# A change to a kernel

A Trainium2 kernel in raw Bass. Each change is traced through the code before it is run; then its result is given, and at the end why.

## The inputs

From the reference program:

~~~python
D_MODEL = 1024
BATCH = 1
SEQ = 512
DEPTH = 2
DEC_BATCH = 8
DEC_SEQ = 1
PAST_LEN = 512
PAGE_SIZE = 128
N_A_LAYERS = DEPTH // 2
N_B_LAYERS = DEPTH - N_A_LAYERS
SSM_EXPAND = 2
SSM_WIDTH = SSM_EXPAND * D_MODEL
SSM_GROUP = 16
SSM_GROUPS = SSM_WIDTH // SSM_GROUP
SSM_STATE = 64
SSM_CHUNK = 128
DT_MIN = 0.001
DT_MAX = 0.1
HEAD_DIM = 64
N_HEADS = D_MODEL // HEAD_DIM
ATTN_WIDTH = N_HEADS * HEAD_DIM
DILATION_GROUPS = ((128, 1), (512, 4), (2048, 16))
N_GROUPS = len(DILATION_GROUPS)
MAX_WINDOW = max(w for w, _ in DILATION_GROUPS)
ALIBI_MAX_EXP = 8.0
RMS_EPS = 1e-6
NEG_INF = -1e30
kernel_name = 'yoco_s5_dilated_alibi_step'
~~~

The reference program's inputs, by name, type and shape:

~~~text
x_prompt: float32 [1, 512, 1024]
x_sample: float32 [8, 1, 1024]
state_s5_re: float32 [1, 8, 128, 64]
state_s5_im: float32 [1, 8, 128, 64]
cache_kv: float32 [8, 512, 2, 16, 64]
a_norm_pre: float32 [1, 1024]
a_w_in: float32 [1, 1024, 4096]
a_lam_re: float32 [1, 128, 64]
a_lam_im: float32 [1, 128, 64]
a_log_dt: float32 [1, 128]
a_b_re: float32 [1, 128, 64, 16]
a_b_im: float32 [1, 128, 64, 16]
a_c_re: float32 [1, 128, 16, 64]
a_c_im: float32 [1, 128, 16, 64]
a_d: float32 [1, 2048]
a_w_glu: float32 [1, 2048, 4096]
a_b_glu: float32 [1, 4096]
a_w_out: float32 [1, 2048, 1024]
a_norm_post: float32 [1, 1024]
kv_norm: float32 [1024]
w_kv: float32 [1024, 2048]
b_norm_pre: float32 [1, 1024]
b_w_in: float32 [1, 1024, 4096]
b_w_out: float32 [1, 1024, 1024]
b_norm_post: float32 [1, 1024]
~~~

## The kernel

This version passes the check below. Parts that the changes do not touch are left out, as marked.

~~~python
import math
from contextlib import ExitStack
import concourse.bass as bass
from concourse import mybir
F32 = mybir.dt.float32
F32R = mybir.dt.float32r
ALU = mybir.AluOpType
ACT = mybir.ActivationFunctionType
AX_X = mybir.AxisListType.X
P = 128
D = 1024
DT = D // P
W2 = 2048
WT = W2 // P
SEQ = 512
NS = 8
# ... lines 17 to 47 left out
class Dense:
    def __init__(self, nc, mem, name, units, first):
        def sem(x):
            return nc.alloc_semaphore(f"{name}_{x}")
        self.nc = nc
        self.mem = mem
# ... lines 54 to 58 left out
        self.unit_read = sem("unit_read")
# ... lines 60 to 63 left out
    def split_hi(self, act, n, s, turn):
        act.wait_ge(self.landed[s], 16 * (turn + 1))
        act.wait_ge(self.unit_read, n + 1)
# ... lines 67 to 71 left out
    def start(self, pe):
        pe.sem_inc(self.unit_read, 2)
        for a in range(2):
            pe.sem_inc(self.acc_free[a], 1)
    def load_first(self, sp, before=None, total=0):
# ... lines 77 to 83 left out
    def split_hi_first(self, act, before=None, total=0):
        for n in range(2):
            act.wait_ge(self.landed[n], 16)
            if before:
                act.wait_ge(before.unit_read, total + n + 1)
            act.activation(self.mem.wh[n][:, :, :], self.mem.raw[n][:, :, :], ACT.Copy).then_inc(self.hi_ready, 1)
    def split_hi_next(self, act, n, before, total):
        act.wait_ge(self.landed[n], 16)
        act.wait_ge(before.unit_read, total + n + 1)
# ... lines 93 to 97 left out
    def wait_tile(self, eng, t):
        eng.wait_ge(self.unit_read, (t + 1) * self.units + 2)
# ... lines 100 to 102 left out
    def products(self, a, s, xh, xl, k0, first, last, wait_block=None):
        nc, mem = self.nc, self.mem
# ... lines 105 to 113 left out
        ins.then_inc(self.unit_read, 1)
    def first_tiles(self, pe, xh, xl, wait_block):
        nc, mem = self.nc, self.mem
# ... lines 117 to 119 left out
        for k in range(8):
            wait_block(k)
            for a in range(2):
# ... lines 123 to 126 left out
                if k == 7:
                    ins.then_inc(self.unit_read, 1)
# ... lines 129 to 157 left out
    mem = Memory(nc)
    o = 0
    mem.ident, o = mem.at("ident", [P, P], o)
    mem.ones, o = mem.at("ones", [P, P], o)
    mem.vec, o = mem.at("vec", [P, NVEC], o)
    mem.cst, o = mem.at("cst", [P, 8], o)
    o = 2048
    mem.xT, o = mem.at("xT", [P, DT, TOK], o)
    mem.acth_at = o
    mem.acth, o = mem.at("act_hi", [P, WT, TOK], o, F32R)
    mem.actl_at = o
    mem.actl, o = mem.at("act_lo", [P, WT, TOK], o, F32R)
    mem.ring_at = o
    mem.raw, mem.wh, mem.wl = [], [], []
# ... lines 172 to 179 left out
    mem.rest = o
    return mem
class Norm:
    def __init__(self, nc, mem, name, at):
        def sem(x):
            return nc.alloc_semaphore(f"{name}_{x}")
        self.nc, self.mem, self.name = nc, mem, name
# ... lines 187 to 222 left out
        mem = self.mem
# ... lines 224 to 237 left out
        mem = self.mem
# ... lines 239 to 265 left out
def intake(nc, mem, ten, dram):
    R = mem.rest
    mem.XH, o = mem.at("XH", [P, 2, NP, YC], R)
    xh_end = o
    mem.Ct, o = mem.at("Ct", [P, 2, NP, CH], o)
    mem.apow, o = mem.at("apow", [P, L + 1, 2, NP], o)
    mem.kts, o = mem.at("kernel_rows", [P, WT, 2 * P - CH], o)
    mem.p3_at = mem.scan_at = o
    mem.Bt, o = mem.at("Bt", [P, 2, NP, CH], o)
    mem.cb, o = mem.at("cb", [P, L, 2, NP], o)
    U = []
    mem.ux_at = o
# ... lines 278 to 286 left out
    mem.a8, o = mem.at("a8_matrix", [P, 2, 2, NP], o)
# ... lines 288 to 308 left out
    mem.Xs, a = mem.at("Xs", [P, 2, NP, NS], 2048)
    mem.C_early, a = mem.at("c_tab_early", [P, BP, 2, P], a)
    mem.so, a = mem.at("state_out", [P, 2, NS, NP], a)
    mem.srow = [mem.at(f"state_rows{z}", [NP, NS + 1, P], (8192, 2048)[z])[0] for z in range(2)]
# ... lines 313 to 330 left out
    dn = Dense(nc, mem, "u_proj", 1, [w[:, :, cols(n)] for n in range(2)])
    mem.z_proj = nxt = Dense(nc, mem, "z_proj", 1, [w[:, :, W2 + P * n:W2 + P * n + P] for n in range(2)])
    with ExitStack() as ctx:
        def sem(x):
            return nc.alloc_semaphore(f"intake_{x}")
# ... lines 336 to 346 left out
        mem.chunks_stored = chunks_stored = [sem("chunks_stored0"), sem("chunks_stored1")]
# ... lines 348 to 421 left out
        def _(act):
# ... lines 423 to 490 left out
            for i in range(2):
# ... lines 492 to 494 left out
                act.wait_ge(dn.unit_read, WT + i + 1)
# ... lines 496 to 805 left out
def gate_and_scan(nc, mem, ten, dram):
# ... lines 807 to 817 left out
    mem.terms, a = mem.at("couple_terms", [P, 2, 2, BP, NC // 2], a)
    mem.total, a = mem.at("couple_sum", [P, 2, BP, NC // 2], a)
    mem.final_at = a
    terms, total = mem.terms, mem.total
    a, mem.U_early = mem.actl_at + DT * TOK * 4, []
# ... lines 823 to 827 left out
    with ExitStack() as ctx:
        def sem(x):
            return nc.alloc_semaphore(f"scan_{x}")
        dn = mem.z_proj
# ... lines 832 to 906 left out
def outputs(nc, mem, ten, dram):
# ... lines 908 to 925 left out
    mem.glu = nxt = Dense(nc, mem, "glu", 2, [w_glu[:, 8 * n:8 * n + 8, W2:W2 + P] for n in range(2)])
# ... lines 927 to 931 left out
    with ExitStack() as ctx:
        def sem(x):
            return nc.alloc_semaphore(f"outputs_{x}")
        t_full, t_moved = sem("toeplitz_full"), sem("toeplitz_moved")
# ... lines 936 to 943 left out
        mem.states_stored = s_out
# ... lines 945 to 963 left out
        def _(pe):
            def toeplitz(m):
# ... lines 966 to 970 left out
                ins.then_inc(t_full, 1)
            def products(m):
                b, s = m // 2, m % 2
                if b >= 2:
                    pe.wait_ge(U_in[b % 2], 16 * (b // 2))
                if b >= 1:
                    pe.wait_ge(tab, b)
                pe.wait_ge(t_moved, m + 1)
                if m >= 2:
                    pe.wait_ge(y_moved, 2 * m - 2)
                for c in range(4):
                    for e in range(2):
                        g = 8 * s + 2 * c + e
                        nc.tensor.matmul(aux[2 * s + e][0:YC, P * c:P * c + P], U[b][:, g, :], T[b % 2][:, :, CH * g:CH * g + CH],
                                         start=c == 0, stop=False, skip_group_check=True)
                for c in range(4):
                    for z in range(2):
                        for e in range(2):
                            q = slice(64 * e, 64 * e + 64)
                            ins = nc.tensor.matmul(aux[2 * s + e][0:YC, P * c:P * c + P], mem.XH[q, z, 4 * m + c, :],
                                                   C8[b][q, 4 * s + c, z, :], start=False, stop=z == 1, skip_group_check=True)
                            if c == 3 and z == 1:
                                ins.then_inc(y_full, 1)
            def state_rows(r):
                pe.wait_ge(ended, r // 3 + 1)
                for i, at in enumerate((0, P, 1024 - P)):
                    z, n = divmod(3 * r + i, NS + 1)
                    nc.tensor.transpose(acc[1][0:NP, at:at + P],
                                        so[:, z, n - 1, :] if n else mem.XH[:, z, :, NC], mem.ident[:, :])
            def rows(m):
                pe.wait_ge(y_moved, 2 * m + 2)
                if m:
                    pe.wait_ge(gel, m)
                if m > 10:
                    pe.wait_ge(s_free, m - 10)
                if m >= 10:
                    state_rows(m - 10)
                nc.tensor.transpose(acc[1][:, 255 + SEQ:256 + TOK], Yt[m % 2][NC:C_LAST, 0, :], mem.ident[NC:C_LAST, NC:C_LAST])
                for j in range(L):
                    ins = nc.tensor.transpose(acc[1][:, 256 + NC * j:256 + NC * j + NC], Yt[m % 2][0:NC, j, :],
                                              mem.ident[0:NC, 0:NC])
                ins.then_inc(r_full, 1)
            toeplitz(0)
            for m in range(WT):
                if m + 1 < WT:
                    toeplitz(m + 1)
                products(m)
                if m:
                    rows(m - 1)
            rows(WT - 1)
            nxt.start(pe)
            nxt.early_tile(pe, mem.acth, mem.actl, lambda k: pe.wait_ge(lo_r, k + 3))
        @block.scalar
        def _(act):
            def copy_t(m):
                act.wait_ge(t_full, m + 1)
                if m >= 4:
                    act.wait_ge(y_full, 2 * m - 6)
                act.activation(T[m // 2 % 2][:, :, P * (m % 2):P * (m % 2) + P],
                               acc[0][:, :].rearrange("p (j k) -> p j k", j=L), ACT.Copy).then_inc(t_moved, 1)
            def copy_y(m):
                if m >= 2:
                    act.wait_ge(r_full, m - 1)
                for h in range(2):
                    act.wait_ge(y_full, 2 * m + h + 1)
                    act.activation(Yt[m % 2][:, :, :].rearrange("n j (c e o) -> n e j c o", e=2, o=CH)[:, h, :, :, :],
                                   aux[2 * (m % 2) + h][0:YC, :].rearrange("n (c j o) -> n j c o", c=4, j=L),
                                   ACT.Copy).then_inc(y_moved, 1)
            def gelu(m):
                act.wait_ge(r_full, m + 1)
                act.wait_ge(lo_r, m + 1)
                act.activation(yt[m % 2][:, :], columns(acc[1]), ACT.Gelu_apprx_tanh).then_inc(gel, 1)
                act.wait_ge(gel, m + 1)
                act.activation(mem.acth[:, m, :], yt[m % 2][:, :], ACT.Copy).then_inc(hi_r, 1)
            def copy_state_rows(r):
                act.wait_ge(r_full, r + 11)
                rows, at = srow[r // 3], 3 * (r % 3)
                act.activation(rows[:, at:at + 2, :],
                               acc[1][0:NP, 0:2 * P].rearrange("p (s m) -> p s m", m=P), ACT.Copy)
                act.activation(rows[:, at + 2, :], acc[1][0:NP, 1024 - P:1024], ACT.Copy).then_inc(s_free, 1)
            copy_t(0)
            for m in range(WT):
# ... lines 1053 to 1058 stand in the diff
                    copy_state_rows(m - 11)
            nxt.split_hi_first(act)
            gelu(WT - 1)
            copy_state_rows(WT - 11)
            nxt.split_hi(act, 2, 0, 1)
        @block.vector
        def _(v):
            v.sem_inc(lo_r, 2)
            v.sem_inc(mul, 1)
            def build(b):
                if b >= 3:
                    v.wait_ge(y_full, 4 * b - 4)
                c_table(mem, v, b, t1, t2, C8[b], mul, b - 1)
                v.sem_inc(tab, 1)
                if b == 1:
                    couple(mem, v, mem.a8, NB - 1, 0, 1, mem.terms, mem.total, chain, 0)
            count = [0]
            def link(ins):
                count[0] += 1
                ins.then_inc(fin, 1)
                v.wait_ge(fin, count[0])
            def final(z):
                hr, hi = (mem.XH[:, y, :, C_FIRST:C_LAST].rearrange("p c s -> p s c") for y in range(2))
                x, y, op = ((hr, hi, ALU.subtract), (hi, hr, ALU.add))[z]
                ar = mem.apow[:, 1, 0, :].unsqueeze(1).broadcast_to([P, NS, NP])
                ai = mem.apow[:, 1, 1, :].unsqueeze(1).broadcast_to([P, NS, NP])
                v.tensor_tensor(so[:, z, :, :], x, ar, ALU.mult)
                link(v.tensor_tensor(s2[:, :, :], y, ai, ALU.mult))
                link(v.tensor_tensor(so[:, z, :, :], so[:, z, :, :], s2[:, :, :], op))
                link(v.tensor_tensor(so[:, z, :, :], so[:, z, :, :], mem.Xs[:, z, :, :].rearrange("p c s -> p s c"), ALU.add))
                v.sem_inc(ended, 1)
            def low(m):
                v.wait_ge(hi_r, m + 1)
                v.tensor_tensor(mem.actl[:, m, :], yt[m % 2][:, :], mem.acth[:, m, :].bitcast(F32),
                                ALU.subtract).then_inc(lo_r, 1)
            build(1)
            for b in range(1, NB):
                low(2 * b - 2)
                if b + 1 < NB:
                    build(b + 1)
                if b in (5, 6):
                    final(b - 5)
                low(2 * b - 1)
            for m in range(WT - 2, WT):
                low(m)
def glu(nc, mem, ten, dram):
    o = mem.rest
    mem.yh, o = mem.at("y_hi", [P, WT, TOK], o, F32R)
    mem.yl, o = mem.at("y_lo", [P, WT, TOK], o, F32R)
    mem.glu_end = o
    sg, zt, yt = [], [], []
    for s in range(2):
        for name, l in (("sig", sg), ("z_in", zt), ("y_f32", yt)):
            t, o = mem.at(f"{name}{s}", [P, TOK], o)
            l.append(t)
    w = blocks(ten["a_w_glu"][0, :, :])
    with ExitStack() as ctx:
        def sem(x):
            return nc.alloc_semaphore(f"gate_{x}")
        dn = mem.glu
        w_out = blocks(ten["a_w_out"][0, :, :])
        mem.a_out = nxt = Dense(nc, mem, "a_out", 2, [w_out[:, 8 * n:8 * n + 8, 0:P] for n in range(2)])
        z_in = [sem("z_in0"), sem("z_in1")]
        gated, prod = sem("gated"), sem("product")
        hi_r, lo_r = sem("hi_ready"), sem("lo_ready")
        block = ctx.enter_context(nc.Block())
        @block.sync
        def _(sp):
            def tile(i, s, h, have=0):
                for a in range(have, 2):
                    for u in range(2):
                        at = bass.ds((i + WT) * P - a * W2, P)
                        dn.load(sp, 4 * i + 2 * a + u, u, w[:, 8 * u:8 * u + 8, at])
                sp.wait_ge(prod, i + 1)
                sp.dma_start(zt[s][:, :], dram["z"][cols(i), :]).then_inc(z_in[s], 16)
            sp.sem_inc(prod, 2)
            tile(0, 0, 0, 2)
            paired(sp, 1, WT, tile)
            nxt.load_first(sp, dn, 4 * WT)
            nxt.load_second(sp, [w_out[:, 8 * n:8 * n + 8, P:2 * P] for n in range(2)])
# ... lines 1139 to 1194 left out
def residual(nc, mem, name, dn, ten_w, units, xh, xl, gains, o_at, norm_at, natural=False, next_norm=None,
# ... lines 1196 to 1203 left out
    with ExitStack() as ctx:
        def sem(x):
            return nc.alloc_semaphore(f"{name}_{x}")
# ... lines 1207 to 1316 left out
    mem.kv_norm = Norm(nc, mem, "norm_kv", mem.glu_end + 6 * TOK * 4)
    wk = blocks(ten["w_kv"])
    mem.proj = Dense(nc, mem, "proj", 1, [wk[:, :, cols(n)] for n in range(2)])
    residual(nc, mem, "a_out", mem.a_out, ten["a_w_out"][0, :, :], 2, mem.yh, mem.yl, V_APOST, mem.acth_at, mem.glu_end,
             next_norm=mem.kv_norm, nxt=mem.proj, tokens=(ten["x_prompt"][0, :, :], ten["x_sample"][:, 0, :]))
BQ = 3 * DT
# ... lines 1323 to 1332 left out
def mixer(nc, mem, ten, dram):
# ... lines 1334 to 1339 left out
    vT, qT, S, PT = [], [], [], []
# ... lines 1341 to 1365 left out
    linv, o = mem.at("prob_scale", [P, 8], o)
    scT, o = mem.at("d_scoresT", [P, 3, NS, N_HEADS], o)
    rows, o = mem.at("sample_rows", [P, P], o)
    od, o = mem.at("d_out", [P, DT, NS], o)
    y_s, o = mem.at("gated_sample", [P, DT, NS], o)
    drow, o = mem.at("distance_row", [P, P + 1], o)
    scol, o = mem.at("slope_column", [P, 3], o)
    pick, o = mem.at("sequence_of_row", [P, NS], o)
    st, o = mem.at("d_stats", [P, 4], o)
    prod_at = o
    prod, o = mem.at("d_products", [P, 3, HALF, P], o)
    qrow, _ = mem.at("q_rows", [3 * NS, P], 1408)
    qb = [mem.at(f"q_spread{n}", [P, HALF, 3, P], at)[0]
          for n, at in enumerate((mem.actl_at, mem.actl_at + 3 * TOK * 4, q_at))]
    at, a = mem.at("k_rows0", [P, HALF, 2, P], mem.actl_at + 3 * TOK * 4 + 3 * HALF * P * 4)
    assert a <= mem.actl_at + DT * TOK * 4
    krow = [at, mem.at("k_rows1", [P, HALF, 2, P], vt_at)[0]]
    V = []
    half = 4096
    for n, at in enumerate([x + half * i for i in range(4) for x in (mem.rest, k_end, k_end + 4 * half)] +
                           [s_at, s_at + half, q_at, q_at + half]):
        V.append(mem.at(f"v_rows{n}", [P, D], at)[0])
    a = q_at + 2 * half
    qkz, a = mem.at("qk_new", [P, 3, P], a)
    sc, a = mem.at("d_scores", [P, KEYS], a)
    PTd, a = mem.at("d_probsT", [P, 2, P + 16], a)
    assert a <= s_at
    vnew, a = mem.at("v_new", [NS, D], pt_at)
    diag, a = mem.at("p_new_diagonal", [P, P], a)
    pnew, a = mem.at("p_new", [NS, P + 16], a)
    joined = [mem.at("d_joined0", [P, D], a)[0], mem.at("d_joined1", [P, D], vt_at)[0]]
    assert a + half <= pt_at + 2 * 4 * 3 * P * 4
    raw_at = [near_at, mem.ring_at, mem.ring_at + half, mem.ring_at + 4 * half]
    high_at = [prod_at, mem.ring_at + 2 * half, mem.ring_at + 3 * half, mem.ring_at + 5 * half]
    for at in (mem.acth_at, mem.actl_at):
        for i in range(2):
            raw_at.append(at + DT * TOK * 4 + 2 * half * i)
            high_at.append(at + DT * TOK * 4 + 2 * half * i + half)
    mem.wh.append(mem.at("w_hi2", [P, 8, P], s_at, F32R)[0])
    mem.wl.append(mem.at("w_lo2", [P, 8, P], s_at + half, F32R)[0])
    wo = [mem.at(f"w_out{k}", [P, D], raw_at[k])[0] for k in range(DT)]
    wol = [mem.at(f"w_out_lo{k}", [P, D], raw_at[k], F32R)[0] for k in range(DT)]
    woh = [mem.at(f"w_out_hi{k}", [P, D], high_at[k], F32R)[0] for k in range(DT)]
    xr, a = mem.at("x_rows", [P, 5, D], mem.rest)
    prow = []
    for s in range(2):
        t, a = mem.at(f"y_part{s}", [P, D], a)
        prow.append(t)
    grow, a = mem.at("gain_rows", [P, D], a)
    ysq, a = mem.at("y_squares", [P, D], a)
    ysum, a = mem.at("y_sums", [P, 8], a)
    yroot, a = mem.at("y_roots", [P, 8], a)
    yrstd, a = mem.at("y_rstd", [P, 8], a)
    assert a <= r_end
    ot, _ = mem.at("attn_out", [P, DT, TOK], mem.acth_at)
    kR, _ = mem.at("k_residue", [P, DT, TOK], mem.acth_at)
    zb, _ = mem.at("zb", [P, DT, TOK], mem.actl_at)
    mem.ylo, _ = mem.at("o_lo", [P, DT, TOK], mem.acth_at, F32R)
    mem.yhi, _ = mem.at("o_hi", [P, DT, TOK], mem.actl_at, F32R)
    acc, aux = mem.acc, mem.aux
    bank = [acc[1][:, 0:512], acc[1][:, 512:1024]]
    const = ten["constants"]
    cache = ten["cache_kv"].rearrange("s t z h d -> s t z (h d)")
    wk, wb = blocks(ten["w_kv"]), blocks(ten["b_w_in"][0, :, :])
    token = [0, P, 2 * P, 3 * P, TOK - P]
    order = [0, 1, 2, 4, 3]
    home = [acc[0], acc[1], mem.pair[1], acc[0], acc[1]]
    def weights(t):
        if t < 2 * DT:
            return wk[:, :, cols(t)]
        if t < 2 * DT + BQ:
            f, g = divmod(t - 2 * DT, 3)
            return wb[:, :, cols(DT * g + f)]
        return wb[:, :, cols(BQ + t - 2 * DT - BQ)]
    Q0, Z0 = 2 * DT, 2 * DT + BQ
    def slot_of(t, i):
        return SLOTS * (t - Q0) + i
    def turned_at(t):
        if t < 2:
            return ()
# ... lines 1446 to 1451 stand in the diff
        for u in range(8):
            unit_at[9 * (f + 1) + u] = 8 * f + u
    slot_for = {n: s for s, n in unit_at.items()}
    last_slot = slot_for[UNITS - 1] + LAG + 2
    def acc_of(t):
        f = t - Z0
        if f < 4:
            return 0, DT + 1 + t - Q0
        return (f + 1) % 2, (DT + 1 + BQ + 4 if f % 2 else DT + 1) + (f - 4) // 2
    def unit(n):
        f, r, h = n // 8, n // 2 % 4, n % 2
        return f, h, r, slice(HD * h, HD * h + HD)
    with ExitStack() as ctx:
        def sem(x):
            return nc.alloc_semaphore(f"mix_{x}")
        dn, nm = mem.proj, mem.kv_norm
        kv_ready, t_full, t_moved = sem("kv_ready"), sem("rows_transposed"), sem("rows_moved")
        kv_out, tab_in, kr_ready = sem("kv_stored"), sem("tables_in"), sem("k_residue_ready")
        q_ready, z_raw, z_ready = sem("q_ready"), sem("z_raw"), sem("z_ready")
        s_full, biased, minned = sem("scores"), sem("biased"), sem("row_min")
        exped, scaled, summed = sem("exped"), sem("scaled"), sem("prob_sum")
        p_full, p_moved = sem("probs_transposed"), sem("probs_moved")
        o_full, o_moved = sem("out_full"), sem("out_moved")
        gated, y_hi, y_lo = sem("gated"), sem("y_hi"), sem("y_lo")
        smp_full, smp_moved, new_kv = sem("sample_rows"), sem("sample_rows_moved"), sem("new_kv_stored")
        d_in, qb_in = [sem("d_rows_in0"), sem("d_rows_in1")], [sem("q_spread0"), sem("q_spread1")]
        qr_full, qr_moved, qr_out = sem("q_rows_full"), sem("q_rows_moved"), sem("q_rows_stored")
        multiplied, scored, zeroed, qk = sem("d_multiplied"), sem("d_scored"), sem("q_sample_zeroed"), sem("qk_new")
        c_in, v_in, vn_in = sem("d_constants_in"), [sem(f"v_in{s}") for s in range(NS)], sem("v_new_in")
        d_full, d_min, d_exp, d_norm = sem("d_scores"), sem("d_max"), sem("d_exped"), sem("d_normed")
        dp_full, dp_moved, dp_new = sem("d_probs"), sem("d_probs_moved"), sem("d_new_moved")
        dv_full, dv_moved, do_full = sem("d_values"), sem("d_values_moved"), sem("d_out_full")
        ys_ready, ys_hi, ys_lo = sem("y_sample"), sem("y_sample_hi"), sem("y_sample_lo")
        dve = sem("dve_chain")
        wo_in = [sem(f"w_out_in{k}") for k in range(DT)]
        wo_hi, wo_lo, wo_lo_v = sem("w_out_hi"), sem("w_out_lo_pool"), sem("w_out_lo_dve")
        xr_full, xr_moved, g_in = sem("x_rows_full"), sem("x_rows_moved"), sem("gain_rows_in")
        r_full, r_squared, r_rooted, r_read = sem("y_rows_full"), sem("y_squared"), sem("y_rooted"), sem("y_rows_read")
        r_scaled, r_ready, r_stored = sem("y_scaled"), sem("y_ready"), sem("y_stored")
        block = ctx.enter_context(nc.Block())
        @block.sync
        def _(sp):
            def store_k():
                sp.wait_ge(t_moved, DT)
                out = ten["p_kv"][0, :, 0, :, :].rearrange("(b t) h d -> b t (h d)", b=4)
                for b in range(4):
                    sp.dma_start(out[b], knat[:, b, :]).then_inc(kv_out, 16)
            def store_v():
                sp.wait_ge(t_moved, 3 * DT)
                out = ten["p_kv"][0, :, 1, :, :].rearrange("(b t) (f e) d -> b t f (e d)", b=4, f=DT)
                for b in range(4):
                    sp.dma_start(out[b], vnat[:, :, b, :]).then_inc(kv_out, 16)
            def tables():
                sp.wait_ge(nm.act_lo, 2 * DT)
                sp.dma_start(near[:, :, :], const[:, 0:1024].rearrange("p (r k) -> p r k", r=4)).then_inc(tab_in, 16)
                sp.dma_start(far[:, :, :], const[:, 1024:1280].rearrange("p (g k) -> p g k", g=2)).then_inc(tab_in, 16)
                sp.dma_start(slope[:, :], const[:, 1280:1328]).then_inc(tab_in, 16)
            def store_new_kv(f):
                sp.wait_ge(smp_moved, 1)
                out = ten["s_kv"][:, SEQ - 1, :, :, :].rearrange("s z h d -> z s (h d)")
                for z in range(2):
                    at = NS * (DT * z + f)
                    sp.dma_start(out[z, :, cols(f)], rows[at:at + NS, :]).then_inc(new_kv, 16)
# ... lines 1515 to 1521 stand in the diff
                    sp.dma_start(krow[i][:, :, z, :],
                                 cache[s:s + 4, at, 0, cols(f)].rearrange("s t x -> t s x")).then_inc(d_in[i], 16)
            def store_q(f):
                sp.wait_ge(qr_moved, f + 1)
                sp.dma_start(dram["q"][f, :, :], qrow[:, :]).then_inc(qr_out, 16)
            def spread_q(f):
                sp.wait_ge(qr_out, 16 * f + 16)
                for h in range(2):
                    if f:
                        sp.wait_ge(scored, 6 * f - 3 + 3 * h)
                    to = qb[spread_at(2 * f + h)]
                    sp.dma_start(to[:, :, :, :], dram["q"][f:f + 1, 3 * HALF * h:3 * HALF * h + 3 * HALF, :]
                                 .rearrange("o (s g) d -> o s g d", g=3).broadcast_to([P, HALF, 3, P])
                                 ).then_inc(qb_in[h], 16)
            def v_rows(n):
                s, z = divmod(n, 2)
                at = slice(0, SEQ - 3, 4) if z else slice(SEQ - P, SEQ)
                sp.dma_start(V[n][:, :], cache[s, at, 1, :]).then_inc(v_in[s], 16)
            def small_tables():
                sp.dma_start(drow[:, 0:P], const[:, 1328:1328 + P]).then_inc(c_in, 16)
                sp.dma_start(scol[:, :], const[:, 1328 + P:1331 + P]).then_inc(c_in, 16)
                sp.dma_start(pick[:, :], const[:, 1331 + P:1331 + P + NS]).then_inc(c_in, 16)
            v_at = {Q0 + 14 + 6 * f: f for f in range(3)}
            rows_at = {Q0 + 6 + 3 * f: f for f in range(DT)}
            for t in range(2, TILES):
                dn.load(sp, t, t % 2, weights(t))
                if t == 12:
                    store_k()
# ... lines 1550 to 1557 stand in the diff
                    store_new_kv(t - Q0 - 8)
                if t in rows_at:
                    store_q(rows_at[t])
                    if rows_at[t]:
                        decode_rows(2 * rows_at[t])
                if t - 1 in rows_at:
                    f = rows_at[t - 1]
                    if f == DT - 1:
                        sp.wait_ge(s_full, 8 * (DT - 1))
                    spread_q(f)
                    if f:
                        decode_rows(2 * f + 1)
                if t in v_at:
                    f = v_at[t]
                    sp.wait_ge(kv_out, 16 * 8)
                    sp.wait_ge(o_full, 2 * f + 2)
                    for n in range(3 * f, 3 * f + 3):
                        v_rows(n)
            sp.wait_ge(o_full, DT)
            sp.wait_ge(new_kv, 16 * 2 * DT)
            sp.dma_start(vnew[:, :], ten["s_kv"][:, SEQ - 1, 1, :, :].rearrange("s h d -> s (h d)")).then_inc(vn_in, 16)
            for n in range(9, 12):
                v_rows(n)
            def load_out(k):
                sp.dma_start(wo[k][:, :], ten["b_w_out"][0, P * k:P * k + P, :]).then_inc(wo_in[k], 16)
            def store_rows(n):
                i, at = order.index(n), token[n]
                yp = ten["y_prompt"][0, :, :].rearrange("(c j) d -> j c d", j=L)
                for h in range(2):
                    sp.wait_ge(r_ready, 2 * i + h + 1)
                    half = slice(512 * h, 512 * h + 512)
                    if n < 4:
                        for j in range(2):
                            sp.dma_start(yp[2 * n + j, :, half], xr[64 * j:64 * j + 64, n, half]).then_inc(r_stored, 16)
                    else:
                        sp.dma_start(ten["y_sample"][:, 0, half], xr[P - NS:P, n, half]).then_inc(r_stored, 16)
            sp.wait_ge(biased, UNITS)
            load_out(0)
            sp.wait_ge(scored, 6 * DT)
            for n in range(12, 2 * NS):
                v_rows(n)
            for k in range(1, 3):
                sp.wait_ge(dn.lo_ready, TILES + k)
                load_out(k)
            sp.wait_ge(dn.unit_read, TILES + 2)
            for k in range(3, DT):
                load_out(k)
            sp.wait_ge(dv_full, 4)
            sp.dma_start(grow[:, :], ten["b_norm_post"][0:1, :].broadcast_to([P, D])).then_inc(g_in, 16)
            for n in order:
                store_rows(n)
            sp.wait_ge(r_stored, 16 * 18)
            sp.wait_ge(mem.cache_moved, 16 * NS)
        @block.gpsimd
        def _(pool):
            def finish_unit(n):
                pool.wait_ge(summed, n + 1)
                i = n % 8
                x = S[n % 4]
                pool.tensor_tensor(x[:, 2, :], x[:, 2, :], x[:, 3, :], ALU.add).then_inc(scaled, 1)
                pool.wait_ge(scaled, 2 * n + 1)
                pool.tensor_scalar(x[:, 0:3, :], x[:, 0:3, :], linv[:, i:i + 1], None, ALU.mult).then_inc(scaled, 1)
            pool.memset(qs[:, :, :, :, :], 0.0).then_inc(zeroed, 1)
            for t in range(TILES):
                if t >= Q0:
                    for i in range(SLOTS):
                        n = unit_at.get(slot_of(t, i) - 1)
                        if n is not None:
                            finish_unit(n)
                if t == 0:
                    pool.wait_ge(dn.hi_ready, 3)
                    pool.tensor_tensor(mem.wl[2][:, :, :], mem.raw[0][:, :, :], mem.wh[2][:, :, :].bitcast(F32),
                                       ALU.subtract).then_inc(dn.lo_ready, 1)
                elif t + 2 < TILES:
                    dn.split_lo(pool, t + 2, t % 2)
            for k in range(4):
                pool.wait_ge(wo_hi, k + 1)
                pool.tensor_tensor(wol[k][:, :], wo[k][:, :], woh[k][:, :].bitcast(F32), ALU.subtract).then_inc(wo_lo, 1)
        @block.tensor
        def _(pe):
            xk = (mem.acth[:, 0:DT, :], mem.actl[:, 0:DT, :])
            xb = (mem.acth[:, DT:, :], mem.actl[:, DT:, :])
            def turn_rows(m):
                f = m % DT
                pe.wait_ge(kv_ready, m + 1)
                if m < DT:
# ... lines 1644 to 1647 left out
                    ins.then_inc(t_full, 1)
                else:
# ... lines 1650 to 1653 left out
                    ins.then_inc(t_full, 1)
                    for r in range(4):
                        ins = nc.tensor.transpose(aux[2][:, cols(r)], residue(vT[f % 2][:, :], r), mem.ident[:, :])
                    ins.then_inc(t_full, 1)
# ... lines 1658 to 1761 left out
            for t in range(Q0, TILES):
                a, turn = acc_of(t)
                pe.wait_ge(dn.acc_free[a], turn)
                if t == Z0 + 4:
                    pe.wait_ge(biased, UNITS)
                pe.wait_ge(dn.lo_ready, t + 3)
                for k in range(8):
# ... lines 1769 to 1773 left out
                    if k == 7:
                        ins.then_inc(dn.unit_read, 1)
# ... lines 1776 to 1788 left out
                if t == Q0:
                    turn_rows(2 * DT - 1)
                    turn_new_kv()
                if t == Z0 + 3:
# ... lines 1793 to 1802 left out
                if t == Z0 + 5:
                    turn_probs_new()
                if t == Z0 + 6:
# ... lines 1806 to 1849 left out
        def _(v):
# ... lines 1851 to 1855 left out
            def kv_tile(m):
                f = m % DT
                dn.wait_tile(v, m)
                if m >= DT + 2:
                    v.wait_ge(t_full, DT + 2 * (f - 1))
# ... lines 1861 to 1960 left out
            for t in range(Q0, TILES):
# ... lines 1962 to 1979 left out
                if t == Z0 + 2:
                    v.wait_ge(q_ready, BQ)
                    new_scores()
                if t == Z0 + 4:
                    v.memset(PTd[:, :, P:P + 16], 0.0)
                    v.memset(pnew[:, P:P + 16], 0.0)
                if t == Z0 + 4:
# ... lines 1987 to 2027 left out
        def _(act):
            def move_rows(m):
                f = m % DT
                if m < DT:
                    act.wait_ge(t_full, m + 1)
                    act.activation(knat[:, :, cols(f)], aux[0][:, :].rearrange("p (b x) -> p b x", b=4),
                                   ACT.Copy).then_inc(t_moved, 1)
                else:
                    for i, dst in enumerate((vnat, vres)):
                        act.wait_ge(t_full, DT + 2 * f + i + 1)
# ... lines 2038 to 2043 left out
                act.wait_ge(qr_full, f + 1)
                if f:
                    act.wait_ge(qr_out, 16 * f)
                act.activation(qrow[:, :], aux[3][0:3 * NS, 0:P], ACT.Copy).then_inc(qr_moved, 1)
            def move_values(part):
                act.wait_ge(dv_full, 2 * part + 2)
                act.activation(joined[part][:, 512:1024], aux[3 - 2 * part][:, :], ACT.Copy).then_inc(dv_moved, 1)
            def q_tile(t):
                f, g = divmod(t - Q0, 3)
                dn.wait_tile(act, t)
                if t == Q0:
                    act.wait_ge(kv_out, 16 * 4)
                if f >= 2:
                    act.wait_ge(s_full, 8 * (f - 1))
                x = columns(acc[0])
                if t == Q0:
                    act.wait_ge(zeroed, 1)
                for e in range(2):
                    half = slice(HD * e, HD * e + HD)
                    act.activation(qs[half, f, :, g, e], x[half, SEQ:TOK], ACT.Copy, scale=HD ** -0.5)
                act.activation(by_residue(qT[f % 2][:, g, :]),
                               x[:, 0:SEQ].rearrange("p (j r c) -> p j r c", j=2, r=4), ACT.Copy,
                               scale=HD ** -0.5).then_inc(q_ready, 1)
                act.wait_ge(q_ready, t - Q0 + 1)
                act.sem_inc(dn.acc_free[0], 1)
            def z_tile(t):
                f = t - Z0
                dn.wait_tile(act, t)
                x, (a, turn) = columns(acc[acc_of(t)[0]]), acc_of(t)
                func, done = (ACT.Copy, z_raw) if f < 5 else (ACT.Silu, z_ready)
                act.wait_ge(scored, 6 * DT - 6 if f < 3 else 6 * DT)
                act.activation(zb[:, f, :], x, func).then_inc(done, 1)
                act.wait_ge(done, f + 1)
                act.sem_inc(dn.acc_free[a], 1)
            def exps(n):
                i = n % 8
                x = S[n % 4][:, :, :].rearrange("p a k -> p (a k)")
                act.wait_ge(minned, n + 1)
                act.activation(x, x, ACT.Exp, scale=-1.0, bias=nmin[:, i:i + 1],
                               accum_out=lsum[:, i:i + 1]).then_inc(exped, 1)
            def move_probs(n):
                f, h, r, half = unit(n)
                act.wait_ge(p_full, n + 1)
                if n >= 8:
                    act.wait_ge(o_full, f)
                act.activation(PT[h][:, r, :, :], aux[n % 2][:, 0:3 * P].rearrange("p (c x) -> p c x", c=3),
                               ACT.Copy).then_inc(p_moved, 1)
            def high(f):
                act.wait_ge(gated, f + 1)
                act.activation(mem.yhi[:, f, 0:SEQ], ot[:, f, 0:SEQ], ACT.Copy).then_inc(y_hi, 1)
            def out_high(k):
                act.wait_ge(wo_in[k], 16)
                if k < 3:
                    act.wait_ge(scored if k == 0 else dn.unit_read, 6 * DT if k == 0 else TILES + 1)
                act.activation(woh[k][:, :], wo[k][:, :], ACT.Copy).then_inc(wo_hi, 1)
            def move_x(n):
                act.wait_ge(xr_full, n + 1)
                act.activation(xr[:, n, :], mem.pair[n % 2][:, :], ACT.Copy).then_inc(xr_moved, 1)
            nm.apply_hi(act, 0)
            act.wait_ge(dn.landed[0], 32)
            act.activation(mem.wh[2][:, :, :], mem.raw[0][:, :, :], ACT.Copy).then_inc(dn.hi_ready, 1)
            for t in range(2 * DT):
                if t:
                    dn.split_hi(act, t + 2, t % 2, t // 2 + 1)
                if t < DT:
                    nm.apply_tile_hi(act, DT, t, DT)
                for m in turned_at(t):
                    move_rows(m)
            for t in range(Q0, TILES):
                for i in range(SLOTS):
                    slot = slot_of(t, i)
                    if i == 2:
                        q_tile(t) if t < Z0 else z_tile(t)
                    n = unit_at.get(slot - 1)
                    if n is not None:
                        exps(n)
                    n = unit_at.get(slot - LAG)
                    if n is not None:
                        move_probs(n)
                    if slot % 9 == 1 and 1 < slot <= 9 * DT + 1:
# ... lines 2124 to 2131 stand in the diff
                    move_rows(2 * DT - 1)
                    move_new_kv()
                if t == Z0 + 4:
                    act.wait_ge(d_min, 1)
                    act.activation(sc[:, :], sc[:, :], ACT.Exp, bias=st[:, 1:2], accum_out=st[:, 2:3]).then_inc(d_exp, 1)
                    for f in range(5):
                        act.activation(zb[:, f, :], zb[:, f, :], ACT.Silu).then_inc(z_ready, 1)
                for f in {Z0 + 5: (0, 1, 2), Z0 + 6: (3, 4), Z0 + 7: (5, 6)}.get(t, ()):
                    high(f)
                if t == Z0 + 6:
                    for k in range(3):
                        out_high(k)
                if t == Z0 + 7:
                    move_values(0)
            high(DT - 1)
            move_values(1)
            out_high(3)
            act.wait_ge(ys_ready, 1)
            act.activation(mem.yhi[:, :, SEQ:TOK], y_s[:, :, :], ACT.Copy).then_inc(ys_hi, 1)
            for k in range(4, DT):
                out_high(k)
                move_x(k - 4)
            move_x(4)
            for i in range(5):
                act.wait_ge(r_full, i + 1)
                act.activation(ysq[:, :], home[i][:, :], ACT.Square, accum_out=ysum[:, i:i + 1]).then_inc(r_squared, 1)
                act.wait_ge(r_squared, i + 1)
                act.activation(yroot[:, i:i + 1], ysum[:, i:i + 1], ACT.Sqrt, scale=1.0 / D,
                               bias=mem.cst[:, 0:1]).then_inc(r_rooted, 1)
INS = ["x_prompt", "x_sample", "state_s5_re", "state_s5_im", "cache_kv", "a_norm_pre", "a_w_in", "a_lam_re",
       "a_lam_im", "a_log_dt", "a_b_re", "a_b_im", "a_c_re", "a_c_im", "a_d", "a_w_glu", "a_b_glu", "a_w_out",
       "a_norm_post", "kv_norm", "w_kv", "b_norm_pre", "b_w_in", "b_w_out", "b_norm_post"]
OUTS = [("y_prompt", (1, SEQ, D)), ("y_sample", (NS, 1, D)), ("p_re", (1, 1, G, ST)), ("p_im", (1, 1, G, ST)),
        ("p_kv", (1, SEQ, 2, N_HEADS, HD)), ("s_re", (1, NS, G, ST)), ("s_im", (1, NS, G, ST)),
        ("s_kv", (NS, SEQ, 2, N_HEADS, HD))]
def trunk(nc, ten, phases=99):
    mem = plan(nc)
    dram = {
        "u": nc.dram_tensor("scratch_u", (W2, TOK), F32, kind="Internal").ap(),
        "z": nc.dram_tensor("scratch_z", (W2, TOK), F32, kind="Internal").ap(),
        "q": nc.dram_tensor("scratch_q", (DT, 3 * NS, P), F32, kind="Internal").ap(),
        "u_chunks": nc.dram_tensor("scratch_u_chunks", (NB, P, BG, YC), F32, kind="Internal").ap(),
    }
    with ExitStack() as ctx:
        mem.acc = [ctx.enter_context(nc.psum_tensor(f"acc{a}", [P, 1024], F32)) for a in range(2)]
        mem.pair = [ctx.enter_context(nc.psum_tensor(f"aux{a}", [P, 1024], F32)) for a in range(2)]
        mem.aux = [mem.pair[a // 2][:, 512 * (a % 2):512 * (a % 2) + 512] for a in range(4)]
        mem.cache_moved = nc.alloc_semaphore("cache_moved")
        parts = (intake, gate_and_scan, outputs, glu, ssm_out, mixer)[:phases]
        for group in (parts[:2], parts[2:]):
            with nc.cleanup_on_exit():
                for f in group:
                    f(nc, mem, ten, dram)
    return mem
def constants(np):
    far = np.float32(-1e30)
    n = np.arange(P)
    at = 4 * (n % 32)[:, None, None] + np.arange(4)[None, :, None]
    own = np.arange(2 * P)[None, None, :] - at - P * (n >= 32)[:, None, None]
    near = np.where((own <= 0) & (own >= -P), own, far)
    own = n[None, :] - n[:, None]
    tabs = [near.reshape(P, 4 * 2 * P), np.where(own <= 0, 4 * own, far),
            np.where((own <= 0) & (own % 4 == 0), 4 * own, far)]
    slopes = -np.broadcast_to(np.array(SLOPE, np.float64).reshape(1, 3 * N_HEADS), (P, 3 * N_HEADS))
    row = np.broadcast_to((n[None, :] - P), (P, P))
    steps = np.array([1.0, 4.0, 4.0]).reshape(3, 1)
    d_slopes = np.tile((np.array(SLOPE, np.float64) * steps).T, (NS, 1))
    pick = (n[:, None] // N_HEADS == np.arange(NS)[None, :]).astype(np.float32)
    return np.concatenate(tabs + [slopes, row, d_slopes, pick], axis=1).astype(np.float32)
def kernel(**inputs):
    import numpy as np
    import concourse.bacc as bacc
    from concourse.bass_utils import run_bass_kernel_spmd
    nc = bacc.Bacc("TRN2", target_bir_lowering=False, num_devices=1)
    arrays, ten = {}, {}
    for name in INS:
        a = np.ascontiguousarray(inputs[name])
        arrays[name] = a
        ten[name] = nc.dram_tensor(name, a.shape, mybir.dt.from_np(a.dtype), kind="ExternalInput").ap()
    arrays["constants"] = constants(np)
    ten["constants"] = nc.dram_tensor("constants", arrays["constants"].shape, F32, kind="ExternalInput").ap()
    for name, shape in OUTS:
        ten[name] = nc.dram_tensor(name, shape, F32, kind="ExternalOutput").ap()
# ... lines 2215 to 2217 left out
~~~

## The check

Each version is built for the chip and then run in the instruction-level simulator with its race detector on. The run must end, and the outputs must be finite and agree with the reference within bounds. A version can fail by a data race, a semaphore race, a deadlock, NaN or inf, wrong values, a read of memory that it has not written, or a refusal by the build. The simulator fills memory that was never written with NaN and refuses most reads of bytes that still belong to an earlier tile. The race detector takes semaphore waits and drains, with what follows from them, as order. Queue order serves between TensorE's matmuls and transposes, except in the row-tile case below; on another engine it does not order a compute instruction's write after an earlier compute instruction's read, whatever the distance. It also counts as data races, when nothing orders them, two engines on one PSUM bank and 32-partition quadrant, reads included; two matmuls from different row tiles of one tiling mode into one bank and quadrant; and two Pool instructions in which different Q7 cores both read or both write the same 16 partitions, the cores being counted from each operand's start partition. A wait on an engine's compute instruction covers its earlier compute instructions. Most reads of SBUF or PSUM bytes last written under another tensor's name are refused, padding included.

## Change 1, to the kernel above

~~~diff
--- before.py
+++ after.py
@@ -1053,6 +1053,9 @@
                 if m + 1 < WT:
                     copy_t(m + 1)
                 copy_y(m)
+                if m % 3 == 0 and m // 3 < NS // 2:
+                    act.dma_start(ten["s_kv"][m // 3, 0:SEQ - 1, :, :, :],
+                                  ten["cache_kv"][m // 3, 1:SEQ, :, :, :]).then_inc(mem.cache_moved, 16)
                 if m:
                     gelu(m - 1)
                 if m >= 11:
@@ -1446,6 +1449,7 @@
         return (t - 2,) if t <= DT else (t - 2, t - 1) if t == DT + 1 else (t - 1,)
     def spread_at(m):
         return 2 if m == 2 * DT - 1 else (m + 1) % 2
+    copy_at = {Q0 + 8 + 5 * i: NS // 2 + i for i in range(NS // 2)}
     score_at = {9 * f + (14 if f else 16) + i: (2 * f + i // 3, i % 3) for f in range(DT) for i in range(6)}
     unit_at = {}
     for f in range(DT):
@@ -1515,7 +1519,7 @@
             def decode_rows(m):
                 f, s, i = m // 2, HALF * (m % 2), m % 2
                 if m < 2:
-                    sp.wait_ge(dn.unit_read, 2 * DT + 2)
+                    sp.wait_ge(t_full, 3 * DT)
                 else:
                     sp.wait_ge(scored, 3 * m - 3)
                 for z, at in enumerate((slice(SEQ - P, SEQ), slice(0, SEQ - 3, 4))):
@@ -1550,8 +1554,9 @@
                 if t == 13:
                     tables()
                     small_tables()
+                if t == Q0 + 7:
+                    store_v()
                 if t == Q0 + 4:
-                    store_v()
                     decode_rows(0)
                     decode_rows(1)
                 if Q0 + 8 <= t < Q0 + 8 + DT:
@@ -2124,8 +2129,8 @@
                         move_q(slot // 9 - 1)
                 if t + 2 < TILES:
                     dn.split_hi(act, t + 2, t % 2, t // 2 + 1)
-                if t < Z0 and (t - Q0) % 3 == 2:
-                    s = (t - Q0) // 3
+                if t in copy_at:
+                    s = copy_at[t]
                     act.dma_start(ten["s_kv"][s, 0:SEQ - 1, :, :, :],
                                   ten["cache_kv"][s, 1:SEQ, :, :, :]).then_inc(mem.cache_moved, 16)
                 if t == Q0:
~~~

### Trace

1. Hunks in order.
- outputs, ACT: `dma_start` of cache_kv to s_kv for m//3, incrementing `mem.cache_moved` by 16, no SBUF or PSUM.
- mixer: new dict `copy_at`.
- `decode_rows`, m < 2: the wait becomes `t_full >= 3 * DT` instead of `dn.unit_read >= 2 * DT + 2`; it guards krow[0] (inside actl) and krow[1] (vt_at).
- SP loop: `store_v()` moves from t = Q0+4 to Q0+7 (t_moved, kv_out, vnat).
- ACT loop: the copies follow `copy_at`.

2. Which copies run? In outputs, m = 0, 3, 6, 9 give 0, 1, 2, 3; m = 12 gives 4, which is not below NS // 2 = 4. In mixer Q0 = 16 and BQ = 24, so Z0 = 40. `copy_at` is {24: 4, 29: 5, 34: 6, 39: 7}, all inside range(Q0, TILES). Eight distinct sequences make 8·16 = 128, and `sp.wait_ge(mem.cache_moved, 16 * NS)` asks for 128. The old code gave eight too.

3. Can a wait on cache_moved be met by mixed increments? The only printed wait asks for the full sum, so no partial count is used. The semaphore is allocated in `trunk`, before both groups. outputs is parts[2] and mixer parts[5], so both are in the second `cleanup_on_exit` group, and no printed increment precedes the first group's end. The last wait comes before the second group's end.

4. Do the early copies touch bytes of others? Destination rows are 0 to 510; `store_new_kv` writes row SEQ-1 = 511 and vnew reads row 511. Sources in cache_kv are only read elsewhere. The DMA is DRAM to DRAM from ACT, same shapes as before. It can stay in flight through glu and ssm_out without holding an SBUF buffer. `ten` is passed to outputs, and `act` is the block's engine.

5. Is 24 the true last value of t_full? `move_rows` waits m + 1 for K tiles, up to 8, and DT + 2f + i + 1 for V, which ends at 8 + 14 + 2 = 24. The V branch prints two `ins.then_inc(t_full, 1)`. So 24 arrives with the last transpose of turn_rows(15), which PE runs at t == Q0 after tile 16's products.

6. krow[0] starts at actl_at + 3·2080 + 3·4·512 = actl_at + 12384 and ends at +16480, below 8·2080 = 16640, inside `xk`'s low half. PE tiles 0 to 15 read it. Old bound: unit_read 18, i.e. tile 15 done. The new bound is later on PE: the Trainium skill's TensorE page says matmuls start and complete in program order, and a wait on the transpose covers earlier products. DVE work before kv_ready 16 is also covered, since turn_rows waits for kv_ready.

7. krow[1] is 4·2·128·4 = 4096 bytes at vt_at, over vT[0] and vT[1]. Previously `store_v` stood in front with t_moved >= 24, which protected turn_rows(15)'s reads of vT[1]. With that wait gone, is anything open? The reads `residue(vT[f % 2][:, :], r)` end in the very increment that makes 24, and move_rows reads PSUM, not vT. The replacement wait closes it. turn_new_kv's lines are left out; neither old wait included it, since ACT's move_rows(15) waits only on t_full.

8. spread_q(0) at t = Q0+7 writes both qb in actl. The SP has by then passed t_full 24, and `store_q(0)` at Q0+6 gives qr_out. Their old bytes were also xk's; PE is finished with them.

9. Could SP hang at decode_rows(0), t = 20? load(20) has been issued. PE at tile 16 needs lo_ready 19, tiles through 16. Nothing there needs a later SP action. The former wait, t_moved 24, required this and an ACT move besides.

10. Is the later store_v safe? q_tile(Q0) waits kv_out 64, which store_k at t = 12 supplies. In ACT's t = Q0 body q_tile comes before move_rows(15), so V stores still cannot enter that count. v_rows first waits `kv_out, 16 * 8` at t = 30, after store_v at t = 23. The sources vnat are next overwritten, as far as printed, by v_rows under that wait. At t = 23 its own wait, t_moved 24, depends on ACT's t = 16 body, so no cycle appears.

11. ACT neighbours: the copy at t = 24 follows split_hi and has no wait; the DMA does not read split output. Removed copies at t = 18, 21 and so on carried no waits.

12. No fault is found. The riskiest access is krow[1]'s DMA over vT without store_v's wait ahead of it; `sp.wait_ge(t_full, 3 * DT)` closes it. The remaining doubt is in left-out lines that might use kv_out or vT. The forecast is a pass.

Verdict before the run: it passes the check (chance of passing: 87 in 100).

### Result

The version passed the check. It also gave the right result on a Trainium2 chip.

## Why change 1 passed

A near version failed with a data race:

~~~text
RaceCondition: Single-core race (core 0)
WRITE(k_rows1_6507) without proper synchronization with prior op READ(vT1_6475) which is PE instruction #7648, but this WRITE is only synchronized with PE instructions through #7647. The current op is SDMA packets on HWDGE queue of SP (qSPDynamicHW) engines 0,1,2,3,4,5,6,7,8,9,10,11,12,13,14,15 (#320 on engine 0).
Prior Instruction I-8220 :  PE Matmult wait:S[mix_rows_moved]>=22 out=[dt.float32@aux0_set+512:[[1024, 128], [1, 128]]] in=[dt.float32@ident_49_set:[[128, 128], [1, 128]], dt.float32@vT1_6475_set:[[512, 128], [1, 128]]] start_tensor_calc=True stop_tensor_calc=True is_transpose=True tile_size=(128, 128) tile_position=(0, 0) 
[cut]
~~~

From that version to this one:

~~~diff
--- before.py
+++ after.py
@@ -1520,5 +1520,5 @@
                 f, s, i = m // 2, HALF * (m % 2), m % 2
                 if m < 2:
-                    sp.wait_ge(dn.unit_read, 2 * DT + 2)
+                    sp.wait_ge(t_full, 3 * DT)
                 else:
                     sp.wait_ge(scored, 3 * m - 3)
~~~

The place most likely to break is `decode_rows(1)`, whose DMA fills `k_rows1` at `vt_at`, over vT. In the kernel before the change, `store_v()` stood just ahead of it with `sp.wait_ge(t_moved, 3 * DT)`, which implied that PE's V transposes were done. Moving `store_v()` to `Q0 + 7` removes that order. The new `sp.wait_ge(t_full, 3 * DT)` restores it: 24 is reached only by the last transpose of `turn_rows(2 * DT - 1)`, and a wait on an engine's compute instruction covers its earlier compute instructions.

The near version kept `sp.wait_ge(dn.unit_read, 2 * DT + 2)`. That value, 18, is met once tile 15's products are done; PE issues that turn only at `t == Q0`, after tile 16. Its message shows the result: WRITE of k_rows1 against READ of vT1 by PE instruction #7648, a transpose that waits for mix_rows_moved >= 22, with the write ordered only through #7647. The rule comes from the check's text and the message: a DMA write over bytes that PE reads needs a wait that covers the reading instruction, or a drain behind it with what follows from that drain.

The trace in hindsight. The forecast was right. Step 7 decided it: it asked what the moved `store_v` wait had protected and closed the question with the t_full count of 24, the very pair in the message, though "over vT[0] and vT[1]" rests on an unprinted vT layout; the message confirms vT1. Step 7's claim that the reads of vT end in the second V increment is borne out by the printed lines of `turn_rows`. Steps 7 and 10 rest partly on left-out lines (turn_new_kv, other readers of vnat); the pass settles those doubts for the simulator, and the chip run gave the right result. Step 9's claim that the new wait needs no later SP action also held.

To carry over. When a store is moved on a DMA queue, list what its wait also ordered for the DMAs behind it; a buffer laid over one that PE reads needs a wait, or a drain with what follows from it, that reaches the old buffer's last reader, here the last transpose rather than the last product.
